# A change to a kernel

A Trainium2 kernel in raw Bass. Each change is traced through the code before it is run; then its result is given, and at the end why.

## The inputs

From the reference program:

~~~python
D_MODEL = 1024
BATCH = 1
SEQ = 128
DEPTH = 1
DEC_BATCH = 1
DEC_SEQ = 256
PAST_LEN = 128
GRID_W = 64
POOL_WIDTH = 512
POOL_GROUPS = 4
POOL_GROUP_DIM = POOL_WIDTH // POOL_GROUPS
POOL_WINDOWS = (2, 4, 8, 16)
MLSTM_HEADS = 4
MLSTM_HEAD_DIM = 128
MLSTM_WIDTH = MLSTM_HEADS * MLSTM_HEAD_DIM
MIX_WIDTH = POOL_WIDTH + MLSTM_WIDTH
N_DIR = 2
GATE_COLS = N_DIR * 2 * MLSTM_HEADS
IN_COLS = POOL_WIDTH + 4 * MLSTM_WIDTH + GATE_COLS
CHUNK = 64
N_EXPERTS = 64
TOP_K = 6
N_EXPERT_GROUPS = 8
TOPK_GROUPS = 4
EXPERT_DIM = 256
SHARED_DIM = 256
ROUTED_SCALE = 2.5
N_MOD = 6
EPS = 1e-6
kernel_name = "hybrid_pool_mlstm_moe_flow_step"
_drawn_inputs = setup_inputs
def setup_inputs(seed: int = 0) -> dict:
    key = jax.random.key(seed)
    ks = jax.random.split(key, 26)
    D = D_MODEL
    H, Dh = MLSTM_HEADS, MLSTM_HEAD_DIM
    def nrm(k, shape, s):
        return jax.random.normal(k, shape, jnp.float32) * s
    def gain(k):
        return 1.0 + nrm(k, (DEPTH, D), 0.05)
    b_i = nrm(ks[0], (DEPTH, N_DIR, 1, H), 0.1)
    b_f = 3.0 + 3.0 * jax.random.uniform(ks[1], (DEPTH, N_DIR, 1, H), jnp.float32)
    return {
        "x_prompt": nrm(ks[2], (BATCH, SEQ, D), 1.0),
        "x_sample": nrm(ks[3], (DEC_BATCH, DEC_SEQ, D), 1.0),
        "state_C": nrm(ks[4], (DEC_BATCH, DEPTH, N_DIR, H, Dh, Dh), 0.3),
        "state_n": nrm(ks[5], (DEC_BATCH, DEPTH, N_DIR, H, Dh), 0.3),
        "state_m": nrm(ks[6], (DEC_BATCH, DEPTH, N_DIR, H), 1.0),
        "c": nrm(ks[7], (DEC_BATCH, D), 1.0),
        "c_ctx": nrm(ks[8], (D,), 1.0),
        "w_ada": nrm(ks[9], (DEPTH, D, N_MOD * D), 0.5 * D ** -0.5),
        "b_ada": nrm(ks[10], (DEPTH, N_MOD * D), 0.1),
        "g_pre_mix": gain(ks[11]),
        "w_in": nrm(ks[12], (DEPTH, D, IN_COLS), D ** -0.5),
        "b_gate": jnp.concatenate([b_i, b_f], axis=2),
        "w_pool": nrm(ks[13], (DEPTH, POOL_GROUPS, POOL_GROUP_DIM, POOL_GROUP_DIM), POOL_GROUP_DIM ** -0.5),
        "pool_scale": 1.0 + nrm(ks[14], (DEPTH, POOL_WIDTH), 0.1),
        "w_out": nrm(ks[15], (DEPTH, MIX_WIDTH, D), MIX_WIDTH ** -0.5),
        "g_post_mix": gain(ks[16]),
        "g_pre_ffn": gain(ks[17]),
        "w_router": nrm(ks[18], (DEPTH, D, N_EXPERTS), D ** -0.5),
        "b_router": nrm(ks[19], (DEPTH, N_EXPERTS), 0.01),
        "w_expert_gu": nrm(ks[20], (DEPTH, N_EXPERTS, D, 2 * EXPERT_DIM), D ** -0.5),
        "w_expert_down": nrm(ks[21], (DEPTH, N_EXPERTS, EXPERT_DIM, D), EXPERT_DIM ** -0.5),
        "w_shared_gu": nrm(ks[22], (DEPTH, D, 2 * SHARED_DIM), D ** -0.5),
        "w_shared_down": nrm(ks[23], (DEPTH, SHARED_DIM, D), SHARED_DIM ** -0.5),
        "g_post_ffn": gain(ks[24]),
    }
def setup_inputs(seed=0):
    import zlib
    import numpy as np
    out = dict(_drawn_inputs(seed))
    spreads = {}
    factors = {'g_post_ffn': 4.048}
    for name, (base, spread) in spreads.items():
        noise = np.random.default_rng([zlib.crc32(name.encode()), seed]).standard_normal(out[name].shape)
        drawn = base * np.exp(spread * noise) if base else spread * noise
        out[name] = __import__('jax').numpy.asarray(drawn.astype(out[name].dtype))
    for name, factor in factors.items():
        out[name] = (out[name] * factor).astype(out[name].dtype)
    return out
~~~

## The kernel

This version passes the check below. Parts that the changes do not touch are left out, as marked.

~~~python
from contextlib import ExitStack
import numpy as np
import concourse.bass as bass
from concourse import mybir
P = 128
D = 1024
NC = D // P
T_CTX, T_LAT = 128, 256
T = T_CTX + T_LAT
NT = T // P
GRID_W = 64
WINDOWS = (2, 4, 8, 16)
H = 4
# ... lines 14 to 29 left out
FIXED = 4
TRIPLES = 6
# ... lines 32 to 43 left out
def plan():
    three = list(range(FIXED, FIXED + TRIPLES))
# ... lines 46 to 52 left out
    for _, name in where:
        if name == "3+1":
            groups.append([(three.pop(0), 3), (one.pop(0), 1)])
# ... lines 56 to 59 left out
    assert not three and not two and not one and len(groups) == FIXED // 2 + total
    out = []
    for g in groups:
        first, made = 0, []
        for r, n in g:
            assert n == blocks_of(r)
            made.append((r, first, n))
            first += n
        assert first == 4
# ... lines 69 to 104 left out
def box(n, w):
    m = np.zeros((n, n))
    for t in range(n):
        lo, hi = max(t - w // 2, 0), min(t + w - w // 2, n)
        m[t, lo:hi] = 1.0 / (hi - lo)
    return m
def pool_constants():
    c = np.zeros((P, len(WINDOWS), T_CTX + 2 * T_LAT), np.float32)
    for g, w in enumerate(WINDOWS):
        c[:, g, 0:T_CTX] = (box(T_CTX, w) - np.eye(T_CTX)).T
        lat = (np.kron(box(T_LAT // GRID_W, w), box(GRID_W, w)) - np.eye(T_LAT)).T
        c[:, g, T_CTX:] = lat.reshape(2, P, T_LAT).transpose(1, 0, 2).reshape(P, 2 * T_LAT)
    return c.reshape(P, -1)
class Chain:
    def __init__(self, engine, semaphore, count=0):
        self.engine, self.semaphore, self.count = engine, semaphore, count
    def add(self, instruction):
        instruction.then_inc(self.semaphore, 1)
        self.count = self.count + 1
    def wait(self):
        self.engine.wait_ge(self.semaphore, self.count)
    def link(self, instruction):
        self.add(instruction)
        self.wait()
def build_layer(nc, t_in, t_out):
    with ExitStack() as ctx:
        cursor = [(nc.sbuf_base + 31) // 32 * 32]
        def at(name, shape, offset, dt=F32):
            return nc.alloc_sbuf_tensor_at(name, shape, dt, offset=offset)
# ... lines 134 to 143 left out
        def sem(name):
            return ctx.enter_context(nc.semaphore(name))
# ... lines 146 to 152 left out
        tT_lo = at("tT_lo", [P, NC, T], cursor[0], F32R)
        hT_at = cursor[0]
        hT = place("hT", [P, NC, T])
        w_hi = [at(f"w_hi{k}", [P, NC // 2, MW], tail[k], F32R) for k in range(2)]
        tT_hi = [at(f"tT_hi{k}", [P, NC // 2, T], tail[2 + k], F32R) for k in range(2)]
# ... lines 158 to 166 left out
        BC = region(24576)
        Z = region(49152)
# ... lines 169 to 176 left out
        xn = at("xn", [P, NT, D], BC)
        g_in = at("g_in", [36, T], BC)
        g_lf = at("g_lf", [36, T], BC + 1536)
        g_t = at("g_t", [36, T], BC + 3072)
        g_b = at("g_b", [36, T], BC + 4608)
        g_u = at("g_u", [36, T], BC + 6144)
        g_mx = at("g_mx", [36, T], BC + 7680)
# ... lines 184 to 191 stand in the diff
        w_pool = at("w_pool", [P, len(WINDOWS), P], BC + 21248)
        g_nat = at("g_nat", [36, 3, T], BC + 15104)
        bc = at("bc", [P, 6, D], BC)
        hgT = at("hgT", [P, NC, P], BC)
        y_hi = at("y_hi", [P, D], BC + 4096, F32R)
        y_lo = at("y_lo", [P, D], BC + 8192, F32R)
        sil = at("sil", [P, F], BC + 12288)
        act = at("act", [P, 2, P], BC + 13312)
        actT = at("actT", [P, 2, P], BC + 14336)
        onehot = [at("onehot0", [P, NT, P], BC + 15360, F32R), at("onehot1", [P, NT, P], BC + 16896, F32R)]
        onehotT = [at("onehotT0", [P, NT, P], BC + 18432, F32R), at("onehotT1", [P, NT, P], Z + 24576, F32R)]
        posm = at("posm", [P, NT, NE], BC + 19968)
        comb = at("comb", [P, NT, NE], BC + 20736)
        comb2 = at("comb2", [P, NT, NE, 2], BC + 21984, F32R)
        wsl = at("wsl", [P, 2], BC + 21536)
        rank0 = at("rank0", [P, N_OVER + 2], BC + 21568)
# ... lines 208 to 214 left out
        poolm = at("poolm", [P, len(WINDOWS), T_CTX + 2 * T_LAT], Z + 32832)
# ... lines 216 to 218 left out
        modT = at("modT", [P, 2, NC, 2], Z + 47584)
# ... lines 220 to 263 left out
        psum = ctx.enter_context(nc.psum_tensor("psum", [P, 8 * 512], F32))
        def bank(b, a=0, z=512):
            return psum[:, 512 * b + a:512 * b + z]
        x_in, ct_in, const_in = sem("x_in"), sem("ct_in"), sem("const_in")
        rows_in, gate_in, pool_in = sem("rows_in"), sem("gate_in"), sem("pool_in")
# ... lines 269 to 276 left out
        mod_ready, modT_done, modT_ready = sem("mod_ready"), sem("modT_done"), sem("modT_ready")
        mod_a_ready, h1_act, h1_dve = sem("mod_a_ready"), sem("h1_act"), sem("h1_dve")
        wgp_ready, gates_done, z_done, z_act, z_dve = (
            sem("wgp_ready"), sem("gates_done"), sem("z_done"), sem("z_act"), sem("z_dve"))
        abs_ready, soft_ready, scans_ready, w_ready, nat_ready = (
            sem("abs_ready"), sem("soft_ready"), sem("scans_ready"), sem("w_ready"), sem("nat_ready"))
        gT_done, gT_ready, em_ready, ktok_done, ktok_ready = (
            sem("gT_done"), sem("gT_ready"), sem("em_ready"), sem("ktok_done"), sem("ktok_ready"))
        w_hi_ready, w_lo_ready, half_used = sem("w_hi_ready"), sem("w_lo_ready"), sem("half_used")
        th_ready, tl_ready, mhi_ready = sem("th_ready"), sem("tl_ready"), sem("mhi_ready")
# ... lines 287 to 315 left out
        def rows_to_dram(engine, m, first, end, semaphore):
            engine.dma_start(mod_dram[m, first:end, :].rearrange("i (j x) -> j i x", j=4), modrow[m:m + 97:32, first:end, :])\
                .then_inc(semaphore, 16)
        def row_from_dram(engine, dst, m, first, semaphore):
            engine.dma_start(dst, mod_dram[m:m + 1, first:first + 2, :].rearrange("m i x -> m (i x)").broadcast_to([P, D]))\
                .then_inc(semaphore, 16)
        w_ada = t_in["w_ada"][0].rearrange("(p c) n -> p c n", c=NC)
        w_in = t_in["w_in"][0].rearrange("(c p) n -> p c n", p=P)
        w_out = t_in["w_out"][0].rearrange("(c p) n -> p c n", p=P)
        w_sgu = t_in["w_shared_gu"][0].rearrange("(p c) n -> p c n", c=NC)
        w_sdn = t_in["w_shared_down"][0].rearrange("(p j) n -> p j n", j=2)
# ... lines 327 to 333 stand in the diff
        assert len(order) % SLOTS == 0 and chunk["s"] % SLOTS == SLOTS - 1
        def chunk_source(name):
            if name[0] == "a" and name != "a":
                i = int(name[1:])
                return w_ada[:, :, 512 * i:512 * (i + 1)]
# ... lines 339 to 346 left out
        z_units = ([("q", i) for i in range(H)] + [("k", i) for i in range(H)] + [("v", i) for i in range(NT)]
                   + [("o", i) for i in range(NT)] + [("u", i) for i in range(NT)])
        by_act = [n for n, (w, _) in enumerate(z_units) if w in "qko"]
        by_dve = [n for n, (w, _) in enumerate(z_units) if w in "vu"]
        ends = {n: w for n, (w, _) in enumerate(z_units) if n + 1 == len(z_units) or z_units[n + 1][0] != w}
        def wait_chunk(engine, name):
            engine.wait_ge(gu_used[chunk[name] % SLOTS], chunk[name] // SLOTS + 1)
        def wait_unit(engine, n):
            if n in ends:
                wait_chunk(engine, ends[n])
# ... lines 357 to 365 stand in the diff
            if k >= 2:
                w, half = SPLIT[k - 2]
                if half == 0:
                    engine.wait_ge(half_used, k // 2)
                else:
                    wait_chunk(engine, w)
        def low(engine, k):
            w, half = SPLIT[k]
            s = chunk[w] % SLOTS
            cs = slice(4 * half, 4 * half + 4)
            engine.wait_ge(w_hi_ready, k + 1)
            engine.tensor_tensor(w_lo[s][:, cs, :], w_gu[s][:, cs, :], w_hi[half][:, :, :].bitcast(F32), ALU.subtract)\
                .then_inc(w_lo_ready, 1)
        def three(t, out, lhs, rhs, start, stop):
            t.matmul(out, lhs[0], rhs[0], start=start, stop=False)
            t.matmul(out, lhs[0], rhs[1], start=False, stop=False)
            return t.matmul(out, lhs[1], rhs[0], start=False, stop=stop)
        SH_BANK = [0, 2, 4]
        STEPS = 8
        def natural(d, tile):
            if d == 0:
                return slice(P * tile, P * tile + P)
            first = T_CTX - 1 if tile == 0 else T - 1 - P * (tile - 1)
            last = first - P
            return slice(first, last if last >= 0 else None, -1)
# ... lines 391 to 420 left out
        def _(sp):
# ... lines 422 to 424 left out
            for i, name in enumerate(order):
# ... lines 426 to 485 left out
        def _(a):
            own = Chain(a, act_own)
            a.wait_ge(zeroed, 1)
            for m, name in enumerate(("c_ctx", "c")):
# ... lines 490 to 495 left out
            for i in range(NT):
                own.link(a.activation(hT[:, 0:4, 0:D // 4], x[:, i, :].rearrange("p (a b) -> p a b", a=4), ACT.Square,
                                      accum_out=sum_sq[:, i:i + 1]))
            a.activation(sum_sq, sum_sq, ACT.Sqrt, bias=eps, scale=1.0 / D).then_inc(sq_ready, 1)
            def high(k):
                w, half = SPLIT[k]
                i = chunk[w]
                a.wait_ge(gu_in[i % SLOTS], 16 * (i // SLOTS + 1))
# ... lines 504 to 519 stand in the diff
            a.dma_start(c0n[:, :, 0:DH], t_in["state_C"][0, 0].rearrange("d h k v -> k (d h) v")).then_inc(state_in, 16)
            with nc.allow_non_contiguous_dma(reason="a few hundred single values"):
                a.dma_start(pool_scale, t_in["pool_scale"][0].rearrange("(g e) -> e g", e=P)).then_inc(pool_in, 16)
                a.dma_start(c0n[:, :, DH:DV].rearrange("p r o -> p (r o)"),
                            t_in["state_n"][0, 0].rearrange("d h k -> k (d h)")).then_inc(state_in, 16)
            a.dma_start(w_router[:, :, :], t_in["w_router"][0].rearrange("(p c) n -> p c n", c=NC)).then_inc(router_in, 16)
            a.dma_start(b_router[:, :], t_in["b_router"][0:1, :].broadcast_to([P, NE])).then_inc(router_in, 16)
            def z_evac(n):
                w, i = z_units[n]
                wait_unit(a, n)
                if w == "q":
                    a.activation(qT[:, i, :], bank(z_bank(n), 0, T), ACT.Copy).then_inc(z_act, 1)
                elif w == "k":
# ... lines 533 to 555 stand in the diff
                    .then_inc(grow2_in, 16)
            high(6)
            high(7)
            a.wait_ge(gT_ready, 1)
            a.activation(emT[:, :, :], gT[:, 1, :, :], ACT.Exp, scale=-1.0).then_inc(em_ready, 1)
            high(8)
            for n in range(11, 14):
                z_evac(n)
            high(9)
            high(10)
            high(11)
            a.wait_ge(ktok_done, 1)
            a.activation(k_tok[:, :], bank(0), ACT.Copy).then_inc(ktok_ready, 1)
            a.wait_ge(pool_in, 48)
            def pool_out(g):
                a.wait_ge(yp_done, g + 1)
                a.activation(hT[:, g, :], bank(4 + g % 2, 0, T), ACT.Copy, scale=pool_scale[:, g:g + 1])\
                    .then_inc(yp_ready, 1)
            for g in range(4):
# ... lines 575 to 577 left out
                a.activation(dT[g % 2][:, :], bank(2 + g % 2, 0, T), ACT.Copy).then_inc(dT_ready, 1)
# ... lines 579 to 585 left out
            a.activation(tT_hi[0][:, :, :], hT[:, 0:4, :], ACT.Copy).then_inc(th_ready, 1)
            def numerators(n):
# ... lines 588 to 592 left out
                for i in range(1, NT):
                    a.activation(nd[n % 2][:, i, :], bank(7, DV * (i - 1), DV * i), ACT.Copy,
                                 scale=gT[:, 2, i, row:row + 1]).then_inc(nd_ready, 1)
                a.activation(c0n[:, row, :], bank(7, 2 * DV, 3 * DV), ACT.Copy).then_inc(c_ready, 1)
            def exponentials(n):
# ... lines 598 to 601 left out
                a.activation(kw[n % 2][:, :], k_tok[:, DH * h:DH * (h + 1)], ACT.Copy,
                             scale=gT[:, 2, 0, row:row + 1]).then_inc(kw_ready, 1)
# ... lines 604 to 606 left out
                for b, (ks, qs) in enumerate(blocks(d)):
                    src = em[d][:, qs, :] if ks == qs else bank(4 + d, P * qs, P * qs + P)
                    ins = a.activation(e_t[n % 2][:, b, :], src, ACT.Exp, bias=gT[:, 0, ks, row:row + 1])
# ... lines 610 to 625 left out
            for m in range(2):
                for k, first in enumerate((4, 8, 6)):
                    row_from_dram(a, bc[:, 3 * m + k, :], m, first, bc_in[m])
            for i in range(NT):
                a.wait_ge(mT_done, i + 1)
                a.activation(tT_hi[1][:, :, P * i:P * i + P], bank(6 + i % 2).rearrange("p (h t) -> p h t", h=H), ACT.Copy)\
                    .then_inc(mhi_ready, 1)
            def norm_mix(i):
# ... lines 634 to 638 left out
                a.activation(sum_sq[:, i:i + 1], sum_sq[:, i:i + 1], ACT.Sqrt, bias=eps, scale=1.0 / D)\
                    .then_inc(msq, 1)
            def norm_x1(i):
                a.wait_ge(x1_ready, i + 1)
                own.link(a.activation(junk[:, :], x[:, i, :], ACT.Square, accum_out=sum_sq2[:, i:i + 1]))
                a.activation(sum_sq2[:, i:i + 1], sum_sq2[:, i:i + 1], ACT.Sqrt, bias=eps, scale=1.0 / D)\
                    .then_inc(xsq, 1)
            def high_part(i):
                a.wait_ge(hp_ready, i + 1)
                a.activation(h_hi[:, i, :], hp[:, :], ACT.Copy).then_inc(hi_ready, 1)
            def h2T_evac(i):
                for half in range(2):
                    a.wait_ge(h2T_done, 2 * i + half + 1)
                    a.activation(hT[:, 4 * half:4 * half + 4, P * i:P * i + P],
                                 bank(2 * i + half).rearrange("p (c t) -> p c t", c=4), ACT.Copy).then_inc(h2T_ready, 1)
# ... lines 654 to 661 left out
            high(12)
            high(13)
# ... lines 664 to 679 left out
            def actT_evac(count):
                a.wait_ge(aT_done, count)
                a.activation(actT[:, :, :], bank(7, 0, F).rearrange("p (j s) -> p j s", j=2), ACT.Copy)\
# ... lines 683 to 687 left out
            def hg_evac(p):
                for n in range(2):
                    a.wait_ge(gathered, p * 2 + (n + 1))
                    a.activation(hg[:, 512 * n:512 * n + 512], bank(n), ACT.Copy).then_inc(hg_ready, 1)
            def hgT_evac(p):
                for n in range(2):
                    a.wait_ge(hgT_done, p * 2 + (n + 1))
                    a.activation(hgT[:, 4 * n:4 * n + 4, :].rearrange("p c s -> p (c s)"), bank(n), ACT.Copy)\
                        .then_inc(hgT_ready, 1)
            def group(p, s_last, loads):
# ... lines 698 to 704 left out
                a.activation(y_hi[:, :], bank(3, 0, 1024), ACT.Copy).then_inc(yhi_ready, 1)
# ... lines 706 to 728 left out
            for i in range(NT):
# ... lines 730 to 732 left out
                a.activation(sum_sq[:, i:i + 1], sum_sq[:, i:i + 1], ACT.Sqrt, bias=eps, scale=1.0 / D)\
                    .then_inc(fsq, 1)
        @block.vector
        def _(v):
            own = Chain(v, dve_own)
            own.add(v.memset(scT[:, :, :], 0.0))
            own.add(v.memset(small[:, :], 0.0))
            own.wait()
# ... lines 741 to 747 stand in the diff
            own.link(v.reciprocal(rstd, sum_sq))
            for i in range(NT):
                v.tensor_scalar(xn[:, i, :], x[:, i, :], rstd[:, i:i + 1], None, ALU.mult).then_inc(xn_ready, 1)
# ... lines 751 to 787 stand in the diff
                    ins = v.tensor_scalar(dst[32:36, P * tile:P * tile + P],
                                          bank(0, 0, T)[64 * b + 32:64 * b + 36, natural(1, tile)],
                                          b_gate[32:36, b:b + 1], None, ALU.add)
                    own.add(ins)
            own.wait()
            v.scalar_tensor_tensor(g_t[:, :], g_lf[:, :], -1.0, g_lf[:, :], ALU.mult, ALU.max).then_inc(abs_ready, 1)
            own.link(v.tensor_scalar(g_lf[:, :], g_lf[:, :], 0.0, None, ALU.min))
            v.wait_ge(soft_ready, 1)
            own.link(v.tensor_tensor(g_lf[:, :], g_lf[:, :], g_t[:, :], ALU.subtract))
            SEG = ((0, T_CTX), (T_CTX, T))
            for lo, hi in SEG:
                own.add(v.tensor_tensor_scan(g_b[:, lo:hi], g_lf[:, lo:hi], g_lf[:, lo:hi], 0.0, ALU.add, ALU.bypass))
            own.wait()
            own.link(v.tensor_tensor(g_u[:, :], g_in[:, :], g_b[:, :], ALU.subtract))
            for (lo, hi), init in zip(SEG, (0.0, m0)):
                own.add(v.tensor_tensor_scan(g_mx[:, lo:hi], g_u[:, lo:hi], g_u[:, lo:hi], init, ALU.max, ALU.max))
            own.wait()
            own.add(v.tensor_scalar(g_lf[:, :], g_mx[:, :], -1.0, None, ALU.mult))
            own.wait()
            v.tensor_tensor(g_b[:, :], g_b[:, :], g_mx[:, :], ALU.add).then_inc(scans_ready, 1)
            v.wait_ge(scans_ready, 1)
            v.wait_ge(w_ready, 2)
            for n, rows in enumerate((g_u, g_b, g_t)):
# ... lines 811 to 817 stand in the diff
                v.tensor_copy(v1[:, z_units[n][1], :, 0:DH], bank(z_bank(n)).rearrange("p (h e) -> p h e", h=H))\
# ... lines 819 to 825 stand in the diff
            one_plus(8, 2).then_inc(mods_final, 1)
            for n in range(14, 17):
                wait_unit(v, n)
                v.tensor_copy(u_tok[:, z_units[n][1], :], bank(z_bank(n))).then_inc(z_dve, 1)
            def outputs(n):
# ... lines 831 to 840 left out
                own.link(v.scalar_tensor_tensor(den, raw, -1.0, raw, ALU.mult, ALU.max))
                own.link(v.tensor_tensor(den, den, emT[:, :, row:row + 1].rearrange("p i o -> p (i o)"), ALU.max))
                own.link(v.reciprocal(rden, den))
                for i in range(NT):
                    dst = hsum[:, i, DH * h:DH * (h + 1)]
                    if d == 0:
                        ins = v.tensor_scalar(dst, t[:, i, 0:DH], rden[:, i:i + 1], None, ALU.mult)
                    else:
                        ins = v.scalar_tensor_tensor(dst, t[:, i, 0:DH], rden[:, i:i + 1], dst, ALU.mult, ALU.add)
# ... lines 850 to 862 left out
            def probabilities(n):
# ... lines 864 to 871 left out
                own.add(v.tensor_tensor(p_t[n % 2][:, 0:cut, :], e_t[n % 2][:, 0:cut, :],
                                        bank(sa, 0, P * cut).rearrange("p (b t) -> p b t", b=cut), ALU.mult))
                v.tensor_tensor(p_t[n % 2][:, cut:4, :], e_t[n % 2][:, cut:4, :],
                                rest.rearrange("p (b t) -> p b t", b=4 - cut), ALU.mult).then_inc(p_ready, 1)
# ... lines 876 to 885 left out
            for i in range(NT):
                v.tensor_tensor(hsum[:, i, :], hsum[:, i, :], o_tok[:, i, :], ALU.mult).then_inc(yml_ready, 1)
            for i in range(NT):
                v.wait_ge(mhi_ready, i + 1)
                v.tensor_tensor(tT_lo[:, 4:8, P * i:P * i + P], bank(6 + i % 2).rearrange("p (h t) -> p h t", h=H),
                                tT_hi[1][:, :, P * i:P * i + P].bitcast(F32), ALU.subtract).then_inc(mT_ready, 1)
            def bcast(k, i):
                return bc[:, k + 3 * (i > 0), :]
            def mix_normed(i):
# ... lines 895 to 899 left out
                v.scalar_tensor_tensor(tn[:, :], bank(2 * i, 0, 1024), rstd[:, i:i + 1], bcast(0, i), ALU.mult, ALU.mult)\
                    .then_inc(tn_ready, 1)
            def modulated(i):
# ... lines 903 to 908 left out
                own.link(v.scalar_tensor_tensor(hp[:, :], x[:, i, :], rstd2[:, i:i + 1], bcast(1, i), ALU.mult, ALU.mult))
# ... lines 910 to 913 left out
            def low_part(i):
                v.wait_ge(hi_ready, i + 1)
                v.tensor_tensor(h_lo[:, i, :], hp[:, :], h_hi[:, i, :].bitcast(F32), ALU.subtract)\
# ... lines 917 to 932 left out
            def sh_a(i):
# ... lines 934 to 936 left out
                v.tensor_tensor(act[:, :, :].rearrange("s j q -> s q j"), sil[:, :].rearrange("s (q j) -> s q j", j=2),
                                bank(SH_BANK[i], F, 2 * F).rearrange("s (q j) -> s q j", j=2), ALU.mult)\
# ... lines 939 to 961 left out
            own.link(v.tensor_scalar(gext[:, :, 0:NG], gsel, BIG, NEG, ALU.mult, ALU.add))
            for i in range(NT):
                own.add(v.tensor_tensor(ext[:, i, 0:NE].rearrange("p (g e) -> p g e", g=NG),
                                        biased[:, i, :].rearrange("p (g e) -> p g e", g=NG),
                                        gsel[:, i, :].unsqueeze(2).broadcast_to([P, NG, NE // NG]), ALU.mult))
# ... lines 967 to 992 left out
            v.tensor_tensor(modrow[:, 10:12, :], modrow[:, 10:12, :], grow[:, 0, :, :], ALU.mult).then_inc(grow2_ready, 1)
            own.link(v.tensor_tensor(comb[:, :, :], s_prob[:, :, :], emask[:, :, :], ALU.mult))
            own.link(v.tensor_reduce(wsum, comb[:, :, :], AX.X, ALU.add))
            own.link(v.reciprocal(wsum, wsum))
            for i in range(NT):
                own.add(v.tensor_scalar(comb[:, i, :], comb[:, i, :], wsum[:, i:i + 1], ROUTED_SCALE, ALU.mult, ALU.mult))
            own.wait()
            own.link(v.tensor_copy(comb2[:, :, :, 0], comb[:, :, :]))
            own.link(v.tensor_tensor(comb2[:, :, :, 1], comb[:, :, :], comb2[:, :, :, 0].bitcast(F32), ALU.subtract))
            v.wait_ge(pos_done, 1)
            ranks = bank(3, 0, NT * NE).rearrange("p (i e) -> p i e", i=NT)
            own.link(v.scalar_tensor_tensor(posm[:, :, :], ranks, 1.0, emask[:, :, :], ALU.add, ALU.mult))
            own.link(v.tensor_scalar(posm[:, :, :], posm[:, :, :], -1.0, None, ALU.add))
            counts = bank(3, NT * NE, NT * NE + NE)
            own.link(v.scalar_tensor_tensor(key[:, :], counts, float(NE), const[:, C_KEY:C_END], ALU.mult, ALU.add))
            own.link(v.tensor_tensor(own_key[:, :], key[0:NE, :], ident[0:NE, 0:NE], ALU.mult))
            own.link(v.tensor_reduce(items[0:NE, 0:1], own_key[:, :], AX.X, ALU.add))
            v.tensor_scalar(beaten[:, :], key[0:NE, :], items[0:NE, 0:1], None, ALU.is_lt).then_inc(beaten_ready, 1)
            def slots_of(e, par, column, first, width, after=None):
                own.add(v.tensor_copy(ident_w[:, :, P + 2 * column:P + 2 * column + 2],
                                      comb2[:, :, bass.ds(e, 1), :].rearrange("p i o w -> p i (o w)")))
                for i in range(NT):
                    dst = onehot[par][:, i, first:first + width]
# ... lines 1016 to 1022 left out
            def make_onehot(k):
                for column, (r, first, n) in enumerate(PLAN[k]):
                    e = r if r < FIXED else v.value_load(table_e[0:1, r:r + 1], min_val=0, max_val=NE - 1)
                    ins = slots_of(e, k % 2, column, BLOCK * first, BLOCK * n)
# ... lines 1027 to 1037 left out
            def onehot_T(p, par, parts):
# ... lines 1039 to 1041 left out
                for column, (first, end) in enumerate(parts):
                    q = slice(first, end)
# ... lines 1044 to 1055 left out
            own.link(v.scalar_tensor_tensor(ranked[:, :], ranks_of[0:NE, :], const[0:NE, C_INDEX:C_INDEX + 1],
                                            experts[0:NE, :], ALU.is_equal, ALU.mult))
            own.link(v.tensor_reduce(items[0:NE, 1:2], ranked[:, :], AX.X, ALU.add))
            v.tensor_scalar(diag_s[:, :], ident[0:NE, 0:NE], items[0:NE, 1:2], None, ALU.mult).then_inc(order_item_ready, 1)
# ... lines 1060 to 1063 left out
            own.link(v.tensor_scalar(alloc[:, :], ranks_of, float(FIRST_SINGLE), -float(BLOCK), ALU.is_ge, ALU.mult))
            own.link(v.tensor_scalar(part[:, :], ranks_of, float(FIXED + TRIPLES), float(BLOCK), ALU.is_lt, ALU.mult))
            own.link(v.tensor_tensor(alloc[:, :], alloc[:, :], part[:, :], ALU.add))
            own.link(v.tensor_scalar(part[:, :], ranks_of, float(FIXED), -float(BLOCK), ALU.is_lt, ALU.mult))
            own.link(v.scalar_tensor_tensor(alloc[:, :], alloc[:, :], float(CAP), part[:, :], ALU.add, ALU.add))
            own.link(v.tensor_tensor(part[:, :], counts, alloc[:, :], ALU.subtract))
# ... lines 1070 to 1076 left out
            own.link(v.scalar_tensor_tensor(mt, ix, const[:, C_RANK:C_RANK + 1], fl, ALU.is_equal, ALU.mult))
            own.link(v.tensor_tensor(match2[:, :, :], match[:, :, :],
                                     experts.unsqueeze(1).broadcast_to([P, ROUNDS, NE]), ALU.mult))
# ... lines 1080 to 1082 left out
            own.link(v.tensor_tensor(match2[:, :, :], match2[:, :, :], match[:, :, :], ALU.mult))
            own.link(v.tensor_reduce(items[:, 1:2], match2[:, :, :].rearrange("p r e -> p (r e)"), AX.X, ALU.add))
            own.link(v.tensor_scalar(items[:, 1:2], items[:, 1:2], FAR, None, ALU.add))
            own.add(v.tensor_scalar(diag_e[:, :], ident[:, 0:N_OVER + 2], items[:, 0:1], None, ALU.mult))
            v.tensor_scalar(diag_r[:, :], ident[:, 0:N_OVER + 2], items[:, 1:2], None, ALU.mult).then_inc(item_ready, 1)
            f_first(2)
            def group_output(p, par):
# ... lines 1090 to 1092 left out
                v.scalar_tensor_tensor(act[:, :, :].rearrange("s j q -> s q j"), sil[:, :].rearrange("s (q j) -> s q j", j=2),
                                       wsl[:, par:par + 1], bank(2, F, 2 * F).rearrange("s (q j) -> s q j", j=2),
                                       ALU.mult, ALU.mult).then_inc(a_ready, 1)
                f_add(p)
            def low_y(p):
                v.wait_ge(yhi_ready, p + 1)
                v.wait_ge(y_ready, p + 1)
                v.tensor_tensor(y_lo[:, :], bank(3, 0, 1024), y_hi[:, :].bitcast(F32), ALU.subtract).then_inc(y_ready, 1)
# ... lines 1101 to 1112 left out
            def over_count():
                own.link(v.tensor_scalar(match[0:1, 0, 0:OVER_PAIRS], const[0:1, C_IOTA:C_IOTA + OVER_PAIRS], 2.0,
                                         index[0:1, ROUNDS - 1, NE - 1:NE], ALU.mult, ALU.is_lt))
# ... lines 1116 to 1118 left out
                own.link(v.tensor_tensor(items[0:1, 3:4], items[0:1, 3:4], items[0:1, 4:5], ALU.subtract))
# ... lines 1120 to 1164 left out
            def gated(i):
                v.wait_ge(fsq, i + 1)
                own.link(v.tensor_tensor(hg[:, :], bank(2 * i, 0, 1024),
                                         gate_rows[:, min(i, 1), :], ALU.mult))
            def result(i):
                own.link(v.reciprocal(rstd[:, i:i + 1], sum_sq[:, i:i + 1]))
                v.scalar_tensor_tensor(x[:, i, :], hg[:, :], rstd[:, i:i + 1], x[:, i, :],
                                       ALU.mult, ALU.add)\
# ... lines 1173 to 1178 left out
        def _(g):
            g.wait_ge(zeroed, 2)
            ada_rows = t_in["b_ada"][0].rearrange("(i j x) -> j i x", i=12, j=4)
            for m in range(2):
                g.dma_start(modrow[m:m + 97:32, :, :], ada_rows).then_inc(rows_in, 16)
                for n, name in enumerate(("g_pre_mix", "g_post_mix", "g_pre_ffn")):
                    g.dma_start(grow[m:m + 97:32, n, :, :], t_in[name][0].rearrange("(i j x) -> j i x", i=2, j=4))\
                        .then_inc(rows_in, 16)
            g.dma_start(wgs[:, :, :], w_in[:, :, 5 * MW:5 * MW + 16]).then_inc(gate_in, 16)
            with nc.allow_non_contiguous_dma(reason="a few single gate and state values"):
                for d in range(2):
                    g.dma_start(b_gate[32 * d:32 * d + H, :], t_in["b_gate"][0, d].rearrange("g h -> h g"))\
# ... lines 1191 to 1200 stand in the diff
            g.wait_ge(hp_ready, NT)
            g.memset(y_hi[:, :].bitcast(F32), 0.0).then_inc(zeroed, 1)
            g.memset(y_lo[:, :].bitcast(F32), 0.0).then_inc(zeroed, 1)
            g.wait_ge(mods_final, 2)
            for i in range(NT):
# ... lines 1206 to 1218 left out
        def _(t):
            def ada(i):
                n = chunk[f"a{i}"]
                s = n % SLOTS
                if i == 0:
                    t.wait_ge(sc_ready, 1)
                t.wait_ge(gu_in[s], 16 * (n // SLOTS + 1))
# ... lines 1226 to 1231 stand in the diff
                                       scT[:, c, :], w_gu[s][:, c, P * j:P * j + P],
                                       start=(c == 0), stop=(c == NC - 1), tile_position=(0, 32 * j))
                ins.then_inc(gu_used[s], 1)
            ada(0)
            ada(1)
            t.wait_ge(const_in, 16)
            for i in range(NT):
                t.wait_ge(xn_ready, i + 1)
                for c in range(NC):
                    ins = t.transpose(psum[:, T * c + P * i:T * c + P * i + P], xn[:, i, P * c:P * c + P], ident)
            ada(2)
            ada(3)
            t.wait_ge(mod_a_ready, 1)
            for i in range(4):
# ... lines 1246 to 1258 stand in the diff
                for half in range(2):
                    t.wait_ge(w_lo_ready, SPLIT.index((w, half)) + 1)
                    if w == "q":
                        t.wait_ge(tl_ready, half + 1)
                    for n in units:
                        i = z_units[n][1]
                        prior = before(n)
                        if half == 0 and prior is not None:
                            if prior in by_act:
                                t.wait_ge(z_act, by_act.index(prior) + 1)
                            else:
                                t.wait_ge(z_dve, by_dve.index(prior) + 1)
                        for j in range(4):
                            c = 4 * half + j
                            if w in "qk":
                                cols = slice(DH * i, DH * (i + 1))
                                ins = three(t, bank(z_bank(n), 0, T), (w_hi[half][:, j, cols], w_lo[s][:, c, cols]),
                                            (tT_hi[half][:, j, :], tT_lo[:, c, :]), c == 0, c == NC - 1)
                            else:
                                cols = slice(P * i, P * (i + 1))
                                ins = three(t, bank(z_bank(n)), (tT_hi[half][:, j, cols], tT_lo[:, c, cols]),
                                            (w_hi[half][:, j, :], w_lo[s][:, c, :]), c == 0, c == NC - 1)
                        if half:
                            ins.then_inc(gu_used[s] if n in ends else z_done, 1)
                    if half == 0:
                        ins.then_inc(half_used, 1)
# ... lines 1285 to 1295 stand in the diff
                    for a_ in range(3):
                        for tile in range(NT):
                            col = T + 24 * a_ + 8 * tile
                            ins = t.matmul(bank(1, col, col + 2 * H), g_nat[:, a_, P * tile:P * tile + P],
# ... lines 1300 to 1307 stand in the diff
                ins = t.transpose(bank(0, DH * h, DH * (h + 1)), kT[:, h, 0:P], ident)
            ins.then_inc(ktok_done, 1)
            t.wait_ge(pool_in, 48)
            t.wait_ge(z_act, 11)
            t.wait_ge(z_dve, 6)
            def differences(g):
                if g >= 2:
                    t.wait_ge(dT_ready, g - 1)
                cols = slice(P * g, P * g + P)
                b = bank(2 + g % 2, 0, T)
                t.matmul(b[:, 0:T_CTX], u_tok[:, 0, cols], poolm[:, g, 0:T_CTX], start=True, stop=True)
                for k in range(2):
                    ins = t.matmul(b[:, T_CTX:T], u_tok[:, 1 + k, cols],
                                   poolm[:, g, T_CTX + T_LAT * k:T_CTX + T_LAT * (k + 1)], start=(k == 0), stop=(k == 1))
# ... lines 1322 to 1342 left out
            def minus_maxima(n):
# ... lines 1344 to 1346 left out
                q = slice(32 * d, 32 * d + H)
# ... lines 1348 to 1362 left out
            def wo_step(n, half, i):
                s = chunk[f"w{n}"] % SLOTS
                for j in range(4):
                    c = 4 * half + j
                    cols = slice(P * i, P * (i + 1))
                    ins = three(t, bank(2 * i + n), (tT_hi[half][:, j, cols], tT_lo[:, c, cols]),
                                (w_hi[half][:, j, :], w_lo[s][:, c, :]), c == 0, c == NC - 1)
                if half == 0 and i == NT - 1:
                    ins.then_inc(half_used, 1)
                elif half == 1 and i == NT - 1:
                    ins.then_inc(gu_used[s], 1)
                elif half == 1 and n == 1:
                    ins.then_inc(wo_done, 1)
            t.wait_ge(w_lo_ready, SPLIT.index(("w0", 0)) + 1)
            t.wait_ge(tl_ready, 3)
            t.wait_ge(p_ready, 2 * H)
            for i in range(NT):
                wo_step(0, 0, i)
            for i in range(NT):
                t.wait_ge(yml_ready, i + 1)
                if i == 0:
                    t.wait_ge(unit_ready, 2 * H)
                    t.wait_ge(c_ready, 2 * H)
# ... lines 1386 to 1391 left out
            for step in range(3 * NT):
# ... lines 1393 to 1395 left out
                if i == 0:
                    t.wait_ge(w_lo_ready, SPLIT.index((f"w{n}", half)) + 1)
# ... lines 1398 to 1405 left out
            def sh_gu(i):
                t.wait_ge(gu_in[s_sh], 16 * PRE)
                for c in range(NC):
                    if c % 4 == 0:
                        t.wait_ge(h2T_ready, 2 * i + c // 4 + 1)
                    ins = t.matmul(bank(SH_BANK[i]), hT[:, c, P * i:P * i + P], w_gu[s_sh][:, c, :],
# ... lines 1412 to 1429 left out
            ada(10)
            ada(11)
# ... lines 1432 to 1439 left out
            for i in range(NT):
                for c in range(NC):
                    ins = t.matmul(bank(6, NE * i, NE * (i + 1)), hT[:, c, P * i:P * i + P], w_router[:, c, :],
# ... lines 1443 to 1491 left out
            def tiles_of(group_slots, width):
                made = []
                for s, first, end in group_slots:
                    for col in range(first, end, width):
                        made.append((s, slice(col, col + width), col + width == end))
# ... lines 1497 to 1609 left out
_OUTS = [(1, T_CTX, D), (1, T_LAT, D), (1, 1, 2, H, DH, DH), (1, 1, 2, H, DH), (1, 1, 2, H)]
def kernel(**inputs):
# ... lines 1612 to 1621 left out
    t_out = [nc.dram_tensor(f"out_{i}", shape, F32, kind="ExternalOutput").ap() for i, shape in enumerate(_OUTS)]
# ... lines 1623 to 1625 left out
~~~

## The check

Each version is built for the chip and then run in the instruction-level simulator with its race detector on. The run must end, and the outputs must be finite and agree with the reference within bounds. A version can fail by a data race, a semaphore race, a deadlock, NaN or inf, wrong values, a read of memory that it has not written, or a refusal by the build. The simulator fills memory that was never written with NaN and refuses most reads of bytes that still belong to an earlier tile. The race detector takes semaphore waits and drains, with what follows from them, as order. Queue order serves between TensorE's matmuls and transposes, except in the row-tile case below; on another engine it does not order a compute instruction's write after an earlier compute instruction's read, whatever the distance. It also counts as data races, when nothing orders them, two engines on one PSUM bank and 32-partition quadrant, reads included; two matmuls from different row tiles of one tiling mode into one bank and quadrant; and two Pool instructions in which different Q7 cores both read or both write the same 16 partitions, the cores being counted from each operand's start partition. A wait on an engine's compute instruction covers its earlier compute instructions. Most reads of SBUF or PSUM bytes last written under another tensor's name are refused, padding included.

## Change 1, to the kernel above

~~~diff
--- before.py
+++ after.py
@@ -184,8 +184,9 @@
         em = [at("em0", [P, NT, P], BC), at("em1", [P, NT, P], BC + 9280)]
         nd = [at("nd0", [P, NT, DV], BC + 6144), at("nd1", [P, NT, DV], BC + 7712)]
         kw = [at("kw0", [P, DH], BC + 10816), at("kw1", [P, DH], BC + 11328)]
-        wgp = at("wgp", [P, NC, 100], BC + 12288)
-        wgs = at("wgs", [P, NC, 16], BC + 15488)
+        wg_hi = at("wg_hi", [P, NC, P], BC + 12288, F32R)
+        wg_lo = at("wg_lo", [P, NC, P], BC + 16384, F32R)
+        wgs = at("wgs", [P, NC, 16], BC + 20480)
         e_t = [at("e0", [P, 4, P], BC + 15104), at("e1", [P, 4, P], BC + 17152)]
         p_t = [at("p0", [P, 4, P], BC + 19200), at("p1", [P, 4, P], BC + 21248)]
         dT = [at("dT0", [P, T], BC + 15104), at("dT1", [P, T], BC + 17152)]
@@ -327,7 +328,7 @@
         w_egu = t_in["w_expert_gu"][0].rearrange("e (p c) n -> e p c n", c=NC)
         w_edn = t_in["w_expert_down"][0].rearrange("e (p j) n -> e p j n", j=2)
         COL = {"u": 0, "q": MW, "k": 2 * MW, "v": 3 * MW, "o": 4 * MW}
-        order = ["a0", "a1", "a2", "a3", "q", "a4", "a5", "k", "a6", "a7", "v", "a8", "a9", "o", "u",
+        order = ["a0", "a1", "a2", "a3", "q", "a4", "a5", "k", "v", "a6", "a7", "o", "u", "a8", "a9",
                  "w0", "w1", "a10", "a11", "s"]
         chunk = {name: i for i, name in enumerate(order)}
         PRE = len(order) // SLOTS
@@ -357,9 +358,10 @@
             else:
                 engine.wait_ge(z_done, n + 1 - sum(m < n for m in ends))
         def z_bank(n):
-            return 2 + z_units[n][1]
+            w, i = z_units[n]
+            return (1, 2, 6, 7)[i] if w == "q" else 2 + i
         def before(n):
-            same = [m for m in range(n) if z_units[m][1] == z_units[n][1]]
+            same = [m for m in range(n) if z_bank(m) == z_bank(n)]
             return same[-1] if same else None
         SPLIT = [(w, half) for w in ("q", "k", "v", "o", "u", "w0", "w1") for half in range(2)]
         def half_free(engine, k):
@@ -504,16 +506,12 @@
                 half_free(a, k)
                 a.activation(w_hi[half][:, :, :], w_gu[i % SLOTS][:, 4 * half:4 * half + 4, :], ACT.Copy)\
                     .then_inc(w_hi_ready, 1)
+            high(0)
             a.wait_ge(modT_ready, 1)
-            for c in range(NC // 2, NC):
+            for c in range(NC):
                 for m, (lo, hi) in enumerate(((0, T_CTX), (T_CTX, T))):
-                    a.activation(hT[:, c, lo:hi], psum[:, T * c + lo:T * c + hi], ACT.Identity,
+                    a.activation(tT_hi[c // 4][:, c % 4, lo:hi], psum[:, T * c + lo:T * c + hi], ACT.Identity,
                                  bias=modT[:, 0, c, m:m + 1], scale=modT[:, 1, c, m:m + 1]).then_inc(h1_act, 1)
-            high(0)
-            a.wait_ge(h1_dve, NC)
-            a.activation(tT_hi[0][:, :, :], hT[:, 0:4, :], ACT.Copy).then_inc(th_ready, 1)
-            a.wait_ge(h1_act, NC)
-            a.activation(tT_hi[1][:, :, :], hT[:, 4:8, :], ACT.Copy).then_inc(th_ready, 1)
             high(1)
             a.dma_start(poolm[:, :, :].rearrange("p g n -> p (g n)"), t_in["pool_constants"]).then_inc(pool_in, 16)
             a.dma_start(w_pool[:, :, :], t_in["w_pool"][0].rearrange("g c e -> c g e")).then_inc(pool_in, 16)
@@ -533,23 +531,23 @@
                     a.activation(kT[:, i, :], bank(z_bank(n), 0, T), ACT.Copy, scale=DH ** -0.5).then_inc(z_act, 1)
                 else:
                     a.activation(o_tok[:, i, :], bank(z_bank(n)), ACT.Sigmoid).then_inc(z_act, 1)
-            a.wait_ge(abs_ready, 1)
-            own.link(a.activation(g_t[:, :], g_t[:, :], ACT.Exp, scale=-1.0))
-            a.activation(g_t[:, :], g_t[:, :], ACT.Ln, bias=1.0).then_inc(soft_ready, 1)
             high(2)
             for n in range(4):
                 z_evac(n)
             high(3)
+            a.wait_ge(abs_ready, 1)
+            own.link(a.activation(g_t[:, :], g_t[:, :], ACT.Exp, scale=-1.0))
+            a.activation(g_t[:, :], g_t[:, :], ACT.Ln, bias=1.0).then_inc(soft_ready, 1)
+            high(4)
+            for n in range(4, 8):
+                z_evac(n)
+            high(5)
             a.wait_ge(scans_ready, 1)
             a.activation(g_t[:, 0:T_CTX], g_u[:, 0:T_CTX], ACT.Exp, bias=g_lf[:, T_CTX - 1:T_CTX]).then_inc(w_ready, 1)
             a.activation(g_t[:, T_CTX:T], g_lf[:, T_CTX:T], ACT.Exp, bias=m0).then_inc(w_ready, 1)
             for d in range(2):
                 a.dma_start(t_out[4][0, 0, d].rearrange("(h o) -> h o", o=1),
                             g_b[32 * d:32 * d + H, T_CTX - 1:T_CTX]).then_inc(m_out, 16)
-            high(4)
-            for n in range(4, 8):
-                z_evac(n)
-            high(5)
             a.wait_ge(mod_a_ready, 1)
             for m in range(2):
                 a.dma_start(grow[m:m + 97:32, 0, :, :], t_in["g_post_ffn"][0].rearrange("(i j x) -> j i x", i=2, j=4))\
@@ -741,7 +739,8 @@
             v.memset(eps, EPS).then_inc(zeroed, 1)
             own.add(v.memset(modrow[:, :, :], 0.0))
             v.memset(grow[:, :, :, :], 0.0).then_inc(zeroed, 1)
-            own.add(v.memset(wgp[:, :, :], 0.0))
+            own.add(v.memset(wg_hi[:, :, :].bitcast(F32), 0.0))
+            own.add(v.memset(wg_lo[:, :, :].bitcast(F32), 0.0))
             own.add(v.memset(v1[:, :, :, DH:DV], 1.0))
             own.wait()
             v.wait_ge(sq_ready, 1)
@@ -751,37 +750,39 @@
             def ada_evac(i):
                 if i == 0:
                     v.wait_ge(rows_in, 16 * 8)
-                wait_chunk(v, f"a{max(i, 3)}")
+                wait_chunk(v, f"a{max(i, 2 + i % 2)}")
                 b = 6 + i % 2
                 v.tensor_tensor(modrow[:, i, :], bank(b, P * (i % 4), P * (i % 4) + P), modrow[:, i, :], ALU.add)\
                     .then_inc(mod_ready, 1)
             def one_plus(i, g):
                 return v.scalar_tensor_tensor(modrow[:, i:i + 2, :], modrow[:, i:i + 2, :], 1.0, grow[:, g, :, :],
                                               ALU.add, ALU.mult)
-            for i in range(4):
+            v.wait_ge(gate_in, 16 * 5)
+            for d in range(2):
+                for g in range(2):
+                    here = slice(64 * g + 32 * d, 64 * g + 32 * d + H)
+                    there = slice(8 * d + 4 * g, 8 * d + 4 * g + H)
+                    own.link(v.tensor_copy(wg_hi[:, :, here], wgs[:, :, there]))
+                    v.tensor_tensor(wg_lo[:, :, here], wgs[:, :, there], wg_hi[:, :, here].bitcast(F32), ALU.subtract)\
+                        .then_inc(wgp_ready, 1)
+            for i in (0, 2, 1, 3):
                 ada_evac(i)
             v.wait_ge(mod_ready, 4)
             one_plus(2, 0).then_inc(mod_a_ready, 1)
-            v.wait_ge(gate_in, 16 * 5)
-            for d in range(2):
-                for g in range(2):
-                    v.tensor_copy(wgp[:, :, 64 * g + 32 * d:64 * g + 32 * d + H], wgs[:, :, 8 * d + 4 * g:8 * d + 4 * g + H])\
-                        .then_inc(wgp_ready, 1)
             v.wait_ge(modT_done, 1)
             v.tensor_copy(modT[:, :, :, :].rearrange("p a c m -> p (a c m)"), bank(6, P, P + 32)).then_inc(modT_ready, 1)
             v.wait_ge(modT_ready, 1)
-            for c in range(NC // 2):
-                for m, (lo, hi) in enumerate(((0, T_CTX), (T_CTX, T))):
-                    v.tensor_scalar(hT[:, c, lo:hi], psum[:, T * c + lo:T * c + hi], modT[:, 1, c, m:m + 1],
-                                    modT[:, 0, c, m:m + 1], ALU.mult, ALU.add).then_inc(h1_dve, 1)
-            low(v, 0)
             for half in range(2):
                 cs = slice(4 * half, 4 * half + 4)
-                v.wait_ge(gates_done, half + 1)
-                v.wait_ge(th_ready, half + 1)
+                for c in range(4 * half, 4 * half + 4):
+                    for m, (lo, hi) in enumerate(((0, T_CTX), (T_CTX, T))):
+                        v.tensor_scalar(hT[:, c, lo:hi], psum[:, T * c + lo:T * c + hi], modT[:, 1, c, m:m + 1],
+                                        modT[:, 0, c, m:m + 1], ALU.mult, ALU.add).then_inc(h1_dve, 1)
+                v.wait_ge(h1_dve, NC * (half + 1))
+                v.wait_ge(h1_act, NC * (half + 1))
                 v.tensor_tensor(tT_lo[:, cs, :], hT[:, cs, :], tT_hi[half][:, :, :].bitcast(F32), ALU.subtract)\
                     .then_inc(tl_ready, 1)
-            v.wait_ge(gates_done, 2)
+            v.wait_ge(gates_done, 1)
             for b, dst in enumerate((g_in, g_lf)):
                 own.add(v.tensor_scalar(dst[0:32, :], bank(0, 0, T)[64 * b:64 * b + 32, :], b_gate[0:32, b:b + 1], None, ALU.add))
                 for tile in range(NT):
@@ -811,7 +812,7 @@
                 v.tensor_copy(g_nat[0:32, n, :], rows[0:32, :]).then_inc(nat_ready, 1)
                 v.tensor_copy(g_nat[32:36, n, 0:T_CTX], rows[32:36, natural(1, 0)]).then_inc(nat_ready, 1)
                 v.tensor_copy(g_nat[32:36, n, T_CTX:T], rows[32:36, T - 1:T_CTX - 1:-1]).then_inc(nat_ready, 1)
-            for i in range(4, 8):
+            for i in range(4, 6):
                 ada_evac(i)
             for n in range(8, 11):
                 wait_unit(v, n)
@@ -819,7 +820,7 @@
                     .then_inc(z_dve, 1)
             v.wait_ge(gT_done, 1)
             v.tensor_copy(gT[:, :, :, :].rearrange("p a i r -> p (a i r)"), bank(1, T, T + 72)).then_inc(gT_ready, 1)
-            for i in range(8, 10):
+            for i in range(6, 10):
                 ada_evac(i)
             v.wait_ge(mod_ready, 10)
             v.tensor_tensor(modrow[:, 4:6, :], modrow[:, 4:6, :], grow[:, 1, :, :], ALU.mult).then_inc(mods_final, 1)
@@ -1191,10 +1192,9 @@
                         .then_inc(gate_in, 16)
                     g.dma_start(m0[32 * d:32 * d + H, :], t_in["state_m"][0, 0, d].rearrange("(h o) -> h o", o=1))\
                         .then_inc(gate_in, 16)
-            g.wait_ge(w_lo_ready, 1)
-            for k in range(1, 12):
+            for k in range(12):
                 low(g, k)
-            g.wait_ge(th_ready, 3)
+            g.wait_ge(th_ready, 1)
             g.tensor_tensor(tT_lo[:, 0:4, :], hT[:, 0:4, :], tT_hi[0][:, :, :].bitcast(F32), ALU.subtract).then_inc(tl_ready, 1)
             low(g, 12)
             low(g, 13)
@@ -1226,6 +1226,7 @@
                 b = 6 + i % 2
                 if i >= 4:
                     t.wait_ge(mod_ready, max(i - 1, 4))
+                    t.wait_ge(z_act, min(i - 1, 4))
                 for c in range(NC):
                     for j in range(4):
                         ins = t.matmul(bank(b, P * (i % 4), P * (i % 4) + P)[32 * j:32 * j + 32, :],
@@ -1246,13 +1247,6 @@
                 ins = t.matmul(bank(6, P + 8 * i, P + 8 * i + 8), modrow[:, i, :],
                                ident.rearrange("p (j r) -> p j r", j=4)[:, :, 0:2], start=True, stop=True)
             ins.then_inc(modT_done, 1)
-            t.wait_ge(wgp_ready, 4)
-            t.wait_ge(h1_act, NC)
-            t.wait_ge(h1_dve, NC)
-            for c in range(NC):
-                ins = t.matmul(bank(0, 0, T)[0:100, :], wgp[:, c, :], hT[:, c, :], start=(c == 0), stop=(c == NC - 1))
-                if c % 4 == 3:
-                    ins.then_inc(gates_done, 1)
             def z_chunk(w):
                 units = [n for n, (name, _) in enumerate(z_units) if name == w]
                 s = chunk[w] % SLOTS
@@ -1285,11 +1279,16 @@
             for w in "qkvou":
                 z_chunk(w)
                 if w == "q":
+                    t.wait_ge(wgp_ready, 4)
+                    for c in range(NC):
+                        ins = three(t, bank(0, 0, T), (wg_hi[:, c, :], wg_lo[:, c, :]),
+                                    (tT_hi[c // 4][:, c % 4, :], tT_lo[:, c, :]), c == 0, c == NC - 1)
+                    ins.then_inc(gates_done, 1)
                     ada(4)
                     ada(5)
-                if w == "k":
-                    ada(6)
-                    ada(7)
+                if w == "o":
+                    ada(8)
+                    ada(9)
                 if w == "v":
                     t.wait_ge(w_ready, 2)
                     t.wait_ge(nat_ready, 9)
@@ -1300,8 +1299,8 @@
                                            ident[0:36, 0:64].rearrange("p (d r) -> p d r", d=2)[:, :, 0:H],
                                            start=True, stop=True)
                     ins.then_inc(gT_done, 1)
-                    ada(8)
-                    ada(9)
+                    ada(6)
+                    ada(7)
             t.wait_ge(z_act, 8)
             t.wait_ge(abs_ready, 1)
             for h in range(H):
~~~

### Trace

1. The hunks, in order.
- `wgp` becomes `wg_hi` (BC+12288..16384) and `wg_lo` (BC+16384..20480). `wgs` moves to BC+20480..20992.
- `order` changes: "v" moves before a6/a7, and a8/a9 move after "u".
- `z_bank`: q units go to banks 1, 2, 6, 7, and `before` compares banks.
- ScalarE: `high(0)` comes first. The modulation now covers c = 0..7 and writes `tT_hi`. Two `th_ready` increments are removed.
- ScalarE: the `abs_ready` and `scans_ready` blocks move later.
- VectorE: memsets of `wg_hi` and `wg_lo`.
- VectorE: new `ada_evac` wait, order (0, 2, 1, 3), a hi/lo split of the gate weights, and modulation over c = 0..7 into `hT`. `low(v, 0)` is removed and `gates_done` is waited at 1.
- VectorE: the `ada_evac` ranges become 4..5 and 6..9.
- GpSimd: `low` for k = 0..11, `th_ready` waited at 1.
- TensorE: `ada` waits on `z_act`, the gate matmul moves after "q" with `three`, and ada(6..9) move.

2. The PSUM source of the modulation. TensorE writes `psum[:, T * c + P * i:T * c + P * i + P]` with T = 384, so chunk c occupies columns 384c..384c+384, on all 128 partitions. A bank holds 512 columns.
- c=0: 0..384, bank 0.
- c=1: 384..768, banks 0 and 1.
- c=2: 768..1152, banks 1 and 2.
- c=3: 1152..1536, bank 2.
- c=4: 1536..1920, bank 3.
- c=7: 2688..3072, bank 5.

In the passing version VectorE read c = 0..3 (banks 0 to 2) and ScalarE read c = 4..7 (banks 3 to 5). The boundary 1536 = 3 × 512 kept the two engines on separate banks.

3. The new ScalarE loop is `a.wait_ge(modT_ready, 1)`, then `for c in range(NC):` with `a.activation(tT_hi[c // 4][:, c % 4, lo:hi], psum[:, T * c + lo:T * c + hi], ...)`. The first trip (c=0, m=0) reads columns 0..128 of bank 0 and raises `h1_act` to 1. The trip c=3, m=1 reads 1280..1536 in bank 2 (`h1_act` = 8). The last trip reads 2816..3072 in bank 5 (`h1_act` = 16). No wait stands inside the loop. The waits directly before it are those in `high(0)` (`gu_in`; `half_free` does nothing for k < 2) and `modT_ready`.

4. The new VectorE loop is `v.wait_ge(modT_ready, 1)`, then for half 0 `v.tensor_scalar(hT[:, c, lo:hi], psum[:, T * c + lo:T * c + hi], ...)` for c = 0..3. The first trip reads columns 0..128 of bank 0 on partitions 0..127, the same bytes as ScalarE's first trip. Is either read ordered after the other? `v.wait_ge(h1_act, NC * (half + 1))` stands after the eight reads of the half, not before them. ScalarE no longer waits on `h1_dve`, since `a.wait_ge(h1_dve, NC)` is removed. Both streams are released by the same `modT_ready` increment and nothing links them.

The Trainium skill, "PSUM — Partial Sum Buffer", states that two engines on one bank and quadrant collide even when both only read, and that ScalarE-read with VectorE-read was measured to do so. The check counts this as a data race. For half 0, banks 0, 1 and 2 are read by both engines without order.

5. Half 1 of the same loop. VectorE passes `h1_act` ≥ 8 and reads c = 4..7 (banks 3 to 5). ScalarE's reads of those banks are increments 9 to 16, which VectorE awaits only afterwards with `h1_act` ≥ 16. The second half is therefore unordered too, on banks 3, 4 and 5.

6. What runs earlier that could fail first? The ada evacuation: `wait_chunk(v, f"a{max(i, 2 + i % 2)}")` gives a2 for i = 0 and 2, and a3 for i = 1 and 3. Bank 6 is written by ada(0) and ada(2), bank 7 by ada(1) and ada(3). VectorE reads bank 6 after a2 completes while ada(3) writes bank 7, and reads bank 7 after a3. The `modT` matmuls into bank 6 wait for `mod_a_ready`, which follows `mod_ready` ≥ 4. These banks stay apart.

7. The gate weights. The memsets fill `wg_hi` and `wg_lo` under their own names and `own.wait()` follows. `wgs` is read after `gate_in` ≥ 80. `own.link` orders the copy into `wg_hi` before the subtraction reads it. The `here` slices are 0..4, 64..68, 32..36 and 96..100, all inside P = 128, and `there` ends at 16. `xn` spans BC..BC+12288, just below `wg_hi`, and `wgs` ends at 20992, below `w_pool` at 21248. The memset uses an F32 view of an F32R tensor, the form already used for `y_hi`. How the builder treats it when a matmul consumes the result is not shown by the printed lines.

8. `g_nat` (BC+15104..19712) now overlaps both `wg_hi` and `wg_lo`. VectorE writes it after `v.wait_ge(gates_done, 1)`, and `gates_done` is raised by the last gate matmul, so the weights are fully read by then. That wait closes the overlap.

9. Counters. `th_ready` loses two increments, and the remaining one after the pool outputs makes 1, matching GpSimd's wait. `tl_ready` counts 2 from VectorE plus 1 from GpSimd, giving the 3 TensorE awaits. `w_lo_ready` is now raised by GpSimd alone, 14 times in order. `order` still holds 20 names with "s" last.

10. q banks. q2 and q3 write banks 6 and 7. The matmuls wait on `tl_ready` ≥ 1, which VectorE raises after reading `modT` out of bank 6 and after its ada evacuations. q0 and q1 overwrite banks 1 and 2, which are covered by `h1_dve` ≥ 8 and `h1_act` ≥ 8 behind `tl_ready` 1. ada(4) writes bank 6 after `z_act` ≥ 3 (q2 evacuated), and ada(5) writes bank 7 after `z_act` ≥ 4. k0 waits for q1 through `before`. k1..k3 (banks 3 to 5) come after TensorE's wait on `tl_ready` ≥ 2, so both engines' reads are done.

11. Cycles. ScalarE evacuates q and runs `high(3)` before waiting on `abs_ready`, and the gate matmul needs only `wgp_ready` and `tl_ready`. VectorE waits for a6..a9 after `gT_done`. ada(8) needs `mod_ready` ≥ 7, which VectorE gives after a6. TensorE runs "u" after ada(8) and ada(9), while `order` loads u before a8. The value of SLOTS and the load loop are left out, so slot reuse there cannot be traced. Any trouble there would come much later than step 4.

12. Weighing. The places before the modulation close by their waits (steps 6 and 7), and the later banks and counters close as well (steps 8 to 10). The unordered ScalarE and VectorE reads of banks 0 to 5 exist on every schedule, because no semaphore links the two loops, and they start right after `modT_ready`. The run is expected to stop there with a PSUM bank conflict reported as a data race, first on bank 0.

Verdict before the run: it fails with a data race (chance of passing: 3 in 100).

### Result

The version failed with a data race.

~~~text
PsumBankConflict: PSUM bank conflict (core 0): Activation READ(psum) and the earlier DVE READ(psum) both use PSUM bank 0, partitions 0-31, and nothing orders them: the earlier instruction is DVE instruction #29 and engine Activation is only synchronized with DVE instructions through #26.
Prior Instruction I-2673 : DVE TensorScalarPtr out=[dt.float32@hT_63_set+384:[[3072, 128], [1, 128]]] in=[dt.float32@psum_set+384:[[4096, 128], [1, 128]], dt.float32@modT_128_set+18:[[32, 128], [1, 1]], dt.float32@modT_128_set+2:[[32, 128], [1, 1]]] op0=AluOpType.mult reverse0=False op1=AluOpType.add reverse1=False apply_transpose=False is_tensor_scalar_addr=False is_scalar_tensor_tensor=False is_tensor_tensor_scan=False negate_second_output=False  update:S[h1_dve]++1
Current Instruction I-1752 : ACT Activation wait:S[modT_ready]>=1 out=[dt.float32r@tT_hi0_66_set:[[1536, 128], [1, 128]]] in=[dt.float32@psum_set:[[4096, 128], [1, 128]], dt.float32@modT_128_set:[[32, 128], [1, 1]], dt.float32@modT_128_set+16:[[32, 128], [1, 1]], 0] func=ActivationFunctionType.Identity  update:S[h1_act]++1
~~~

## Trying a fix

Step 4 found this fault: Activation's first read and DVE instruction #29, on psum columns 384..512 of bank 0, follow the same `modT_ready` without order; step 5 has half 1. VectorE's `h1_act` wait must precede its reads in each half.

~~~diff
--- before.py
+++ after.py
@@ -775,4 +775,5 @@
             for half in range(2):
                 cs = slice(4 * half, 4 * half + 4)
+                v.wait_ge(h1_act, NC * (half + 1))
                 for c in range(4 * half, 4 * half + 4):
                     for m, (lo, hi) in enumerate(((0, T_CTX), (T_CTX, T))):
@@ -780,5 +781,4 @@
                                         modT[:, 0, c, m:m + 1], ALU.mult, ALU.add).then_inc(h1_dve, 1)
                 v.wait_ge(h1_dve, NC * (half + 1))
-                v.wait_ge(h1_act, NC * (half + 1))
                 v.tensor_tensor(tT_lo[:, cs, :], hT[:, cs, :], tT_hi[half][:, :, :].bitcast(F32), ALU.subtract)\
                     .then_inc(tl_ready, 1)
~~~

At 8 increments ScalarE has left banks 0 to 2, at 16 banks 3 to 5, so every VectorE read follows ScalarE's read of its bank, and the halves share no bank. ScalarE waits on nothing from this loop, so no cycle arises, and the counts stay. The risk is a hidden second fault: `high(0)` and `low(g, 0)` now run early, and the region layout behind `w_hi` and `w_lo` is left out. The other printed waits close, so passing is likely. Chance of passing: 82 in 100.

The patched version passed the check.

The pass confirms that `h1_act` before each half's reads orders both bank sets; it was not run on a chip. It cures the fault, step 5's half included. "On `psum` columns 384..512" fits only #29: Activation's read is at 0..128. "Must precede" is too strong: disjoint banks would also do. VectorE gives up running half 0 beside ScalarE's c = 0..3 and half 1 beside its c = 4..7. The forecast's layout risk was a guess at left-out lines.

## Why change 1 failed

The deciding rule is in the message and in the Trainium skill, "PSUM — Partial Sum Buffer": two engines on one bank and quadrant collide, reads against reads and disjoint columns included. The original kernel was protected by its split at column 1536 = 3 × 512. By that page a chip is harmed where the reads overlap in time, with status 1004 and wrong read data (not run).

The trace in hindsight. Step 4 decided it, using the bank map of step 2. Its example pair shared bytes, while the message names VectorE's c=1, m=0 read, at disjoint columns of bank 0.

Step 11 has one false claim: the gate matmul "needs only `wgp_ready` and `tl_ready`". It also stands behind `t.wait_ge(w_lo_ready, ...)` at 1 and 2 in `z_chunk("q")`.

Step 9's `w_lo_ready` count and step 11's slot reuse rested on left-out lines, and step 7 left the F32 memset of F32R tensors open. The patched version keeps `order`, the ada placement and those memsets and passes the check, so none of them fails it.

Step 5's race was not reached in the failing run. Step 12's "no semaphore links the two loops" goes too far: `v.wait_ge(h1_act, NC * (half + 1))` in half 0 puts VectorE's second half after ScalarE's c = 0..3 reads, but those lie in banks 0 to 2, so it orders no pair of reads that share a bank.

To carry over. When a change moves or widens PSUM accesses on TensorE, ScalarE or VectorE, map the columns and partitions of each access to banks and quadrants for every engine that may run beside it. Check that where two engines share a bank and quadrant, waits order one access before the other, reads included; a wait placed after the second access does not.
